# A change to a kernel

A Trainium2 kernel in Tile for eight cores. Each change is traced through the code before it is run; then its result is given, and at the end why.

## The inputs

From the reference program:

~~~python
D_MODEL = 1024
BATCH = 1
SEQ = 512
DEPTH = 1
PLE_DIM = 256
CONV_CH = 512
CONV_WIDTH = 31
ATTN_HEADS = 4
ATTN_HD = 64
ATTN_VD = 2 * ATTN_HD
ATTN_QK = ATTN_HEADS * 2 * ATTN_HD
ATTN_W = ATTN_HEADS * ATTN_VD
POOL_CH = 512
POOL_WINDOWS = (2, 4, 8, 16)
POOL_GROUPS = 4
POOL_GC = POOL_CH // POOL_GROUPS
N_BRANCH = 3
D_FF = 4 * D_MODEL
REL_BUCKETS = 32
REL_MAX_DIST = 128
Q_BLOCK = 128
EPS = 1e-6
IN_SPLITS = (CONV_CH, CONV_CH, ATTN_QK, ATTN_QK, ATTN_W, POOL_CH, N_BRANCH * D_MODEL)
D_IN = CONV_CH * 2 + ATTN_QK * 2 + ATTN_W + POOL_CH + N_BRANCH * D_MODEL
kernel_name = "hybrid_gated_conv_diffattn_pool_block"
_drawn_inputs = setup_float32
def setup_float32(seed: int = 0) -> dict:
    key = jax.random.key(0)
    ks = jax.random.split(key, 32)
    f32 = jnp.float32
    def nrm(k, shape, fan_in):
        return jax.random.normal(k, shape, f32) * (fan_in ** -0.5)
    def gain(k, shape):
        return 1.0 + 0.05 * jax.random.normal(k, shape, f32)
    def small(k, shape):
        return 0.02 * jax.random.normal(k, shape, f32)
    L = DEPTH
    return {
        "x": jax.random.normal(ks[0], (BATCH, SEQ, D_MODEL), f32),
        "p": jax.random.normal(ks[1], (DEPTH, BATCH, SEQ, PLE_DIM), f32),
        "rel_bias": 0.5 * jax.random.normal(ks[2], (REL_BUCKETS, ATTN_HEADS), f32),
        "g_pre_mix": gain(ks[3], (L, D_MODEL)),
        "w_in": nrm(ks[4], (L, D_MODEL, D_IN), D_MODEL),
        "conv_dw_w": nrm(ks[5], (L, CONV_WIDTH, 1, CONV_CH), CONV_WIDTH),
        "conv_dw_b": small(ks[6], (L, CONV_CH)),
        "conv_ln_g": gain(ks[7], (L, CONV_CH)),
        "conv_ln_b": small(ks[8], (L, CONV_CH)),
        "w_conv_out": nrm(ks[9], (L, CONV_CH, D_MODEL), CONV_CH),
        "lam_p": 0.1 * jax.random.normal(ks[10], (L, 4, ATTN_HD), f32),
        "subln_g": gain(ks[11], (L, ATTN_VD)),
        "w_attn_out": nrm(ks[12], (L, ATTN_W, D_MODEL), ATTN_W),
        "pool_w": nrm(ks[13], (L, POOL_GROUPS, POOL_GC, POOL_GC), POOL_GC),
        "pool_scale": gain(ks[14], (L, POOL_CH)),
        "w_pool_out": nrm(ks[15], (L, POOL_CH, D_MODEL), POOL_CH),
        "w_out": nrm(ks[16], (L, D_MODEL, D_MODEL), D_MODEL),
        "g_post_mix": gain(ks[17], (L, D_MODEL)),
        "g_pre_mlp": gain(ks[18], (L, D_MODEL)),
        "w_mlp_in": nrm(ks[19], (L, D_MODEL, D_FF), D_MODEL),
        "w_mlp_out": nrm(ks[20], (L, D_FF, D_MODEL), D_FF),
        "g_post_mlp": gain(ks[21], (L, D_MODEL)),
        "w_ple_proj": nrm(ks[22], (L, PLE_DIM, D_MODEL), PLE_DIM),
        "w_ple_gate": nrm(ks[23], (L, D_MODEL, D_MODEL), D_MODEL),
    }
def setup_float32(seed=0):
    import zlib
    import numpy as np
    out = dict(_drawn_inputs(seed))
    spreads = {}
    factors = {'conv_dw_b': 3.995, 'conv_ln_g': 2.897, 'conv_ln_b': 8.0}
    for name, (base, spread) in spreads.items():
        noise = np.random.default_rng([zlib.crc32(name.encode()), seed]).standard_normal(out[name].shape)
        drawn = base * np.exp(spread * noise) if base else spread * noise
        out[name] = __import__('jax').numpy.asarray(drawn.astype(out[name].dtype))
    for name, factor in factors.items():
        out[name] = (out[name] * factor).astype(out[name].dtype)
    return out
def setup_inputs():
    return {k: jnp.asarray(v).astype(jnp.bfloat16) for k, v in setup_float32(0).items()}
~~~

## The kernel

This version passes the check below. Parts that the changes do not touch are left out, as marked.

~~~python
import ml_dtypes
import numpy as np
import concourse.tile as tile
from concourse import bass, mybir
from concourse.libnrt import PhysicalAddress, get_dma_mask_from_physical
from concourse.replica_groups import logical_to_physical_core_id
BF = mybir.dt.bfloat16
F = mybir.dt.float32
A = mybir.AluOpType
AF = mybir.ActivationFunctionType
AX = mybir.AxisListType
S = 512
D = 1024
EPS = 1e-6
ALL = ("core_a", "core_b", "hbm")
OFF_CA, OFF_CB, OFF_Q, OFF_K, OFF_V, OFF_PU, OFF_GL = 0, 512, 1024, 1536, 2048, 2560, 3072
def input_shard_spec():
    return {
        "x": (None, ALL, None),
        "p": (None, None, ALL, None),
        "rel_bias": (None, ("core_a", "core_b")),
        "pool_scale": (None, ("core_a", "core_b")),
        "conv_dw_w": (None, None, None, ALL),
        "conv_dw_b": (None, ALL),
        "w_mlp_in": (None, None, ALL),
        "w_mlp_out": (None, ALL, None),
    }
def _bucket(n):
    if n < 16:
        return n
    v = np.float32(np.log(np.float32(n) / np.float32(16))) / np.float32(np.log(128 / 16)) * np.float32(16)
    return min(16 + int(v), 31)
# ... lines 33 to 52 left out
    bands = np.zeros((8, 128, 272), np.float32)
    for core in range(8):
# ... lines 55 to 66 left out
def kernel(tc, ins, outs):
    nc = tc.nc
    V, SC, PE, GP, SY = nc.vector, nc.scalar, nc.tensor, nc.gpsimd, nc.sync
# ... lines 70 to 73 left out
    c_dr = nc.inline_tensor(c_np, name="cstb")
    bands_dr = nc.inline_tensor(bands_np, name="bands")
    hank = nc.dram_tensor("hankel", [1, 384], BF, kind="Internal")
    sync_dep = mybir.DependencyInfo(mybir.DependencyClass.Sync, mybir.DependencyReason.DATA)
    with tc.sbuf_pool(name="sb", bufs=1) as sb, tc.psum_pool(name="ps", bufs=8) as ps:
        def bank(nm, dt=F):
            return ps.tile([128, 512 if dt == F else 1024], dt, name=nm, tag="bk")
        def T(nm, shape, dt=BF, **kw):
            return sb.tile(shape, dt, name=nm, **kw)
        def tmp(nm):
            return sb.tile([128, 512], F, name=nm, tag="tmp", bufs=3)
        h_src = [T(f"hs{i}", [128, 128]) for i in range(4)]
        h_all = [T(f"ha{i}", [128, 8, 128]) for i in range(4)]
        g_src, g_all = [T(f"gs{i}", [128, 8, 64]) for i in range(3)], T("g_all", [128, 8, 192])
        u_src, u_all = T("u_src", [128, 8, 64]), T("u_all", [128, 8, 64])
        p_src, p_all = T("p_src", [128, 8, 64]), T("p_all", [128, 8, 64])
        o_src, o_all = T("o_src", [128, 8, 64]), T("o_all", [128, 8, 64])
        x1_src = [T(f"x1s{i}", [128, 128]) for i in range(4)]
        x1_all = [T(f"x1a{i}", [128, 8, 128]) for i in range(4)]
        f_src = [T(f"fs{i}", [128, 8, 128 if i < 3 else 64]) for i in range(5)]
        f_all = [T(f"fa{i}", [128, 8, 128 if i < 3 else 64]) for i in range(5)]
        y_src = [T(f"ys{i}", [128, 256]) for i in range(2)]
        y_all = [T(f"ya{i}", [128, 8, 256]) for i in range(2)]
        recv = [*h_all, g_all, u_all, p_all, o_all, *x1_all, *f_all, *y_all]
        with tc.collective(replica_groups=groups, shared_outs=[r[:] for r in recv], sems=len(recv) + 3) as cc, tc.manual_schedule():
            sems = list(cc.sems)
            def a2a(dst, src):
                sem = sems.pop()
                inc = cc.remote_dma_broadcast_einops(dst[:], src, remote_sem=sem, rearrange="R p S f -> S p R f")
                cc.wait_inc(sem, inc, acquire=[dst[:]])
            def gather(dst, src):
                sem = sems.pop()
                inc = cc.remote_dma_broadcast_einops(dst[:], src, remote_sem=sem, repeat="R p f -> S p R f")
                cc.wait_inc(sem, inc, acquire=[dst[:]])
            def memset(nm, shape, v, dt=BF):
                t = T(nm, shape, dt)
                V.memset(t[:], v)
                return t
            b3 = lambda ap, k: ap.rearrange("p (k t) -> p k t", k=k)
            bc = lambda ap, k: ap.unsqueeze(1).to_broadcast([128, k, 64])
            bt = lambda ap, k: ap.unsqueeze(2).to_broadcast([128, k, 64])
            xo, gpre, csa, oh = T("xo", [128, 512]), T("gpre", [128, 512]), T("csa", [128, 320]), T("oh", [33, 384])
            SY.dma_start(out=xo[:], in_=ins["x"][0].rearrange("t (h c) -> (t h) c", h=2))
            SC.preload_act_table_set("natural_log_exp_and_others")
            SC.dma_start(out=csa[:], in_=a_dr[:, 0:320])
            SC.dma_start(out=gpre[:], in_=bass.AP(ins["g_pre_mix"], 0, [[0, 64], [512, 2], [1, 512]]))
            pid = SY.partition_id()
            ident, e2, e2h = csa[:, 0:128], csa[:, 128:256], csa[:, 256:320]
            eh = memset("eh", [128, 2], -0.5, F)
            eps1 = memset("eps1", [128, 1], EPS, F)
            SC.dma_start(out=oh[:], in_=a_dr[0:33, 320:704])
            up = memset("up", [128, 544], 0.0)
            rel = memset("rel", [33, 1], 1.0)
            taps = memset("taps", [16, 128], 0.0)
            rows = memset("rows", [64, 128], 0.0)
            GP.dma_start(out=rel[0:32, :], in_=ins["rel_bias"][:, :])
            GP.dma_start(out=taps[0:16, 0:64], in_=ins["conv_dw_w"][0, 0:31:2, 0, :])
            GP.dma_start(out=taps[0:15, 64:128], in_=ins["conv_dw_w"][0, 1:31:2, 0, :])
            w_in = ins["w_in"][0].rearrange("(k p) f -> p k f", p=128)
            w_in6 = w_in[:, :, 0:3072].rearrange("p k (c f) -> p k c f", c=6)
            wqk, wc = T("wqk", [128, 8, 2, 64]), T("wc", [128, 8, 2, 64])
            wvp, wgl = T("wvp", [128, 8, 192]), T("wgl", [128, 8, 384])
            cst, bands, hsb = T("cst", [128, 384]), T("bands_sb", [128, 272]), T("hsb", [128, 256])
            anti, e_even, e_odd = cst[:, 0:128], cst[:, 128:256], cst[:, 256:384]
            for i in range(2):
                SY.dma_start(out=wqk[:, :, i, :], in_=w_in6[:, :, 2 + i, bass.ds(pid * 64, 64)])
            for i in range(2):
                SY.dma_start(out=wc[:, :, i, :], in_=w_in6[:, :, i, bass.ds(pid * 64, 64)])
            warm = bank("warm")
            def heat(n):
                for _ in range(n):
                    PE.matmul(warm[:], lhsT=up[:, 0:128], rhs=up[:, 0:512], start=True, stop=True)
            heat(5)
            npow = [0]
            def power(o, i, n, scale=None, after=None):
                npow[0] += 1
                rows_ = o.shape[0]
                v = T(f"pw{npow[0]}", [128, n], F)
                if scale is None:
                    V.tensor_scalar(v[0:rows_, :], i, EPS, None, op0=A.add)
                else:
                    V.tensor_scalar(v[0:rows_, :], i, scale, EPS, op0=A.mult, op1=A.add)
                GP.tensor_tensor(o, v[0:rows_, :], eh[0:rows_, 0:n], op=A.pow)
                if after is not None:
                    V.tensor_scalar(o, o, after, None, op0=A.mult)
            xsq, msh = T("xsq", [128, 512]), T("msh", [128, 1], F)
            SC.activation(xsq[:], xo[:], AF.Square, scale=1.0 / 32, accum_out=msh[:])
            pairf = T("pairf", [128, 128], F)
            V.tensor_copy(pairf[:], e2)
            ms_ps = bank("ms_ps")
            PE.matmul(ms_ps[:, 0:1], lhsT=pairf[:], rhs=msh[:], start=True, stop=True)
            rsx = T("rsx", [128, 1], F)
            SC.activation(rsx[:], ms_ps[:, 0:1], AF.Ln, bias=eps1[:])
            SC.activation(rsx[:], rsx[:], AF.Exp, scale=-0.5)
            xg = T("xg", [128, 512])
            V.tensor_tensor(xg[:], xo[:], gpre[:], op=A.mult)
            dgx = T("dgx", [128, 128])
            V.tensor_scalar(dgx[:], ident, rsx[:], None, op0=A.mult)
            heat(1)
            b_ps = bank("b_ps")
            PE.matmul(b_ps[0:1, 0:384], lhsT=rel[:], rhs=oh[:], start=True, stop=True)
            b_row = T("b_row", [1, 384])
            SC.copy(b_row[:], b_ps[0:1, 0:384])
            SC.dma_start(out=hank[:, :], in_=b_row[:])
            ht_ps = bank("ht_ps")
            for c in range(4):
                PE.matmul(ht_ps[:, c * 128:(c + 1) * 128], lhsT=xg[:, c * 128:(c + 1) * 128], rhs=dgx[:], start=True, stop=True)
            for c in range(4):
                src = ht_ps[:, c * 128:(c + 1) * 128].rearrange("p (t h) -> p h t", h=2)
                dst = h_src[c][:].rearrange("p (h t) -> p h t", h=2)
                if c % 2:
                    SC.copy(dst, src)
                else:
                    hs_ins = V.tensor_copy(dst, src)
            SC.preload_act_table_set("exp_and_others")
            for c in range(4):
                gather(h_all[c], h_src[c][:])
            h_of = lambda k: h_all[k % 4][:, :, (k // 4) * 64:(k // 4) * 64 + 64]
            korder = (0, 4, 1, 5, 2, 6, 3, 7)
            ld = SY.dma_start(out=cst[:], in_=c_dr[:, :])
            tc.add_manual_dep(ld.ins, hs_ins.ins.name, sync_dep, reason="exchanges first")
            SY.dma_start(out=hsb[:], in_=bass.AP(hank, 0, [[1, 128], [1, 256]]))
            SY.dma_start(out=wvp[:, :, 128:192], in_=w_in6[:, :, 5, bass.ds(pid * 64, 64)])
            w_last = SY.dma_start(out=wvp[:, :, 0:128], in_=w_in[:, :, bass.ds((pid // 2) * 128 + OFF_V, 128)])
            pw = T("pw", [64, 128])
            SY.dma_start(out=pw[:], in_=ins["pool_w"][0].rearrange("g c d -> (g c) d")[bass.ds(pid * 64, 64), :])
            SY.dma_start(out=bands[:], in_=bands_dr[bass.ds(pid, 1), :, :].rearrange("a p f -> (a p) f"))
            spot, r0 = {}, 0
            for nm in ("conv_dw_b", "conv_ln_g", "conv_ln_b", "pool_scale", "subln_g", "g_post_mix", "g_pre_mlp", "g_post_mlp"):
                if nm == "conv_dw_b":
                    n = 1
                    GP.dma_start(out=rows[0:1, 0:64], in_=ins[nm][0:1, :])
                else:
                    n = ins[nm].shape[1] // 128
                    GP.dma_start(out=rows[r0:r0 + n, :], in_=ins[nm][0].rearrange("(k p) -> k p", p=128))
                spot[nm] = (r0, r0 + n)
                r0 += n
            lamp = T("lamp", [128, 4, 64])
            GP.dma_start(out=lamp[:].rearrange("p a b -> p (a b)"),
                         in_=ins["lam_p"][0].rearrange("a b -> (a b)").unsqueeze(0).partition_broadcast(128).rearrange("p a f -> p (a f)"))
            p_own = T("p_own", [64, 256])
            for t in y_all:
                GP.memset(t[:], 0.0)
            flight = [w_last]
            def held(ins_, n=3):
                if len(flight) >= n:
                    tc.add_manual_dep(ins_.ins, flight[-n].ins.name, sync_dep, reason="keep the DMA queue short")
                flight.append(ins_)
            def load_w(nm, src, kt, n, step, depth=3):
                w = T(nm, [128, kt, n])
                v = src.rearrange("(k p) f -> p k f", p=128)
                for i in range(0, kt, step):
                    held(SY.dma_start(out=w[:, i:i + step, :], in_=v[:, i:i + step, :]), depth)
                return w
            v_gl = w_in[:, :, bass.ds(pid * 384 + OFF_GL, 384)]
            for i in range(0, 8, 2):
                held(SY.dma_start(out=wgl[:, i:i + 2, :], in_=v_gl[:, i:i + 2, :]), 4)
            wpo = load_w("wpo", ins["w_pool_out"][0], 4, D, 1, 4)
            wco = load_w("wco", ins["w_conv_out"][0], 4, D, 1, 4)
# ... lines 233 to 236 left out
            def load_wo(pieces, after=None, n=3):
                for kk, c in pieces:
                    ld = SY.dma_start(out=wo[:, kk:kk + 4, c:c + 256], in_=wo_v[:, kk:kk + 4, c:c + 256])
                    if after is not None:
                        tc.add_manual_dep(ld.ins, after.ins.name, sync_dep, reason="exchanges first")
                    after = None
                    held(ld, n)
# ... lines 244 to 246 left out
            def load_gate(r, n=3):
                for k in r:
                    held(SY.dma_start(out=wpg[:, k, :], in_=wpg_v[:, k, :]), n)
            def load_rest(after):
                w2_v = ins["w_mlp_out"][0].rearrange("(k p) f -> p k f", p=128)
                for k in (4, 6):
                    ld = SY.dma_start(out=w1[:, k:k + 2, :], in_=w1_v[:, k:k + 2, :])
                    if k == 4:
                        tc.add_manual_dep(ld.ins, after.ins.name, sync_dep, reason="exchanges first")
                    held(ld)
                for k in range(4):
                    held(SY.dma_start(out=w2[:, k, :], in_=w2_v[:, k, :]))
                load_gate(range(1, 8))
            qT, kT = memset("qT", [128, S], 0.0), memset("kT", [128, S], 0.0)
            neg512, ones1 = memset("neg512", [128, 128], -1.0 / 512), memset("ones1", [128, 128], 1.0)
            c512, c128 = memset("c512", [128, 1], 1.0 / 512), memset("c128", [128, 1], 1.0 / 128)
# ... lines 263 to 268 left out
            V.tensor_copy(wt[:], tp_ps[:, 0:16])
            dg = T("dg", [128, 16, 64])
            V.tensor_tensor(dg[:], e2h.unsqueeze(1).to_broadcast([128, 16, 64]),
                            wt[:].unsqueeze(2).to_broadcast([128, 16, 64]), op=A.mult)
            xT_ps = bank("xT_ps", BF)
            for c in range(4):
                PE.transpose(xT_ps[:, c * 128:(c + 1) * 128], xo[:, c * 128:(c + 1) * 128], ident)
            xT = T("xT", [128, 512])
            V.tensor_copy(xT[:].rearrange("p (h c t) -> p c h t", h=2, c=4), xT_ps[:, 0:512].rearrange("p (c t h) -> p c h t", h=2, c=4))
            heat(1)
            def block(t, w, m0, m1, r):
                for i in r:
                    PE.matmul(t[:], lhsT=w[:, korder[i], m0:m1], rhs=h_of(korder[i]), start=i == 0, stop=i == 7)
            wqk_f, wc_f = wqk[:].rearrange("p k c f -> p k (c f)"), wc[:].rearrange("p k c f -> p k (c f)")
            qk, cab = bank("qk"), bank("cab")
            for w, t, r in ((wqk_f, qk, (0, 2)), (wc_f, cab, (0, 2)), (wqk_f, qk, (2, 8))):
                block(t, w, 0, 128, range(*r))
            SC.activation(qT[0:64, :], qk[0:64, :], AF.Copy, scale=0.125)
            V.tensor_copy(kT[0:64, :], qk[64:128, :])
            block(cab, wc_f, 0, 128, range(2, 8))
            nm, pr, sm, rc, dgi, s_ps = {}, {}, {}, {}, {}, {}
            def scores(i):
                n = (i + 1) * 128
                s_ps[i] = s = bank("s_ps")
                PE.matmul(s[:, 0:n], lhsT=qT[:, i * 128:(i + 1) * 128], rhs=kT[:, 0:n], start=True, stop=False)
                if i:
                    PE.matmul(s[:, n - 256:n], lhsT=anti, rhs=hsb[:], start=False, stop=True)
                else:
                    PE.matmul(s[:, 0:128], lhsT=anti, rhs=hsb[:, 128:256], start=False, stop=True)
            def rowmax(i):
                n = (i + 1) * 128
                nm[i] = T(f"nm{i}", [128, 1], F)
                V.tensor_reduce(nm[i][:], s_ps[i][:, 0:n], axis=AX.X, op=A.max, negate=True)
            def expo(i):
                n = (i + 1) * 128
                pr[i], sm[i] = T(f"pr{i}", [128, n]), T(f"sm{i}", [128, 1], F)
                SC.activation(pr[i][:], s_ps[i][:, 0:n], AF.Exp, bias=nm[i][:], accum_out=sm[i][:])
            def recip(i):
                rc[i], dgi[i] = T(f"rc{i}", [128, 1], F), T(f"dg{i}", [128, 128])
                V.reciprocal(rc[i][:], sm[i][:])
                V.tensor_scalar(dgi[i][:], ident, rc[i][:], None, op0=A.mult)
            for i in (3, 2, 1, 0):
                scores(i)
            cth = T("cth", [64, S])
            SC.activation(cth[:], cab[64:128, :], AF.Tanh, scale=0.5)
            rowmax(3)
            expo(3)
            V.scalar_tensor_tensor(up[0:64, 30:542], cth[:], 1.0, cab[0:64, :], op0=A.add, op1=A.mult)
            V.tensor_copy(up[64:128, 29:541], up[0:64, 30:542])
            for i in (2, 1, 0):
                rowmax(i)
                expo(i)
                recip(i + 1)
            vp = T("vp", [128, 4, 192])
            vps = {}
            def vp_mm(t):
                vps[t] = bank("vp_ps")
                for i, k in enumerate(korder):
                    for hh in range(2):
                        PE.matmul(vps[t][hh * 64:hh * 64 + 64, 0:192], lhsT=h_of(k)[:, 2 * t + hh, :], rhs=wvp[:, k, :], start=i == 0, stop=i == 7)
            vp_mm(0)
            rt_ps = bank("rt_ps", BF)
            PE.transpose(rt_ps[:, 0:64], rows[:], ident[0:64, 0:64])
            vp_mm(1)
            recip(0)
            cols = T("cols", [128, 64], F)
            V.tensor_copy(cols[:], rt_ps[:, 0:64])
            V.tensor_copy(vp[:, 0, :], vps[0][:, 0:192])
            V.tensor_copy(vp[:, 1, :], vps[1][:, 0:192])
            col = lambda nm: cols[:, spot[nm][0]:spot[nm][1]]
            cv = bank("cv")
            for j in range(16):
                h2 = (j % 2) * 64
                PE.matmul(cv[h2:h2 + 64, :], lhsT=dg[:, j, :], rhs=up[:, 2 * j:2 * j + 512], start=j < 2, stop=j >= 14)
            SC.activation(u_src[:].rearrange("p s t -> p (s t)"), cv[:], AF.Identity, bias=col("conv_dw_b"))
            a2a(u_all, u_src[:])
            lngh, g08 = T("lngh", [128, 8], F), T("g08", [128, 1], F)
            V.tensor_scalar(lngh[:], cols[:, spot["conv_ln_g"][0]:spot["conv_ln_b"][1]], 0.5, None, op0=A.mult)
            V.tensor_scalar(g08[:], col("subln_g"), 0.8, None, op0=A.mult)
            lprod, lsum = T("lprod", [128, 2, 64], F), T("lsum", [128, 2], F)
            V.tensor_tensor(lprod[:], lamp[:, 0:4:2, :], lamp[:, 1:4:2, :], op=A.mult)
            V.reduce_sum(lsum[:], lprod[:], axis=AX.X)
            lexp, nlam = T("lexp", [128, 2], F), T("nlam", [128, 1], F)
            SC.activation(lexp[:], lsum[:], AF.Exp)
            V.tensor_scalar(nlam[:], lexp[:, 1:2], lexp[:, 0:1], -0.2, op0=A.subtract, op1=A.add)
            pts, pt = {}, {}
            def p_mm(i):
                pts[i] = bank("pt_ps")
                for j in range(i + 1):
                    PE.matmul(pts[i][:, j * 128:(j + 1) * 128], lhsT=pr[i][:, j * 128:(j + 1) * 128], rhs=dgi[i][:], start=True, stop=True)
            def p_ev(i):
                n = (i + 1) * 128
                pt[i] = T(f"pt{i}", [128, n])
                if i % 2:
                    SC.copy(pt[i][:], pts[i][:, 0:n])
                else:
                    V.tensor_copy(pt[i][:], pts[i][:, 0:n])
            o_ps = bank("o_ps")
            def pv(i):
                for j in range(i + 1):
                    PE.matmul(o_ps[:, i * 128:(i + 1) * 128], lhsT=vp[:, j, 0:128], rhs=pt[i][:, j * 128:(j + 1) * 128], start=j == 0, stop=j == i)
            p_mm(3)
            p_ev(3)
            vp_mm(2)
            V.tensor_copy(vp[:, 2, :], vps[2][:, 0:192])
            p_mm(2)
            p_ev(2)
            vp_mm(3)
            V.tensor_copy(vp[:, 3, :], vps[3][:, 0:192])
            p_mm(1)
            p_ev(1)
            p_mm(0)
            p_ev(0)
            pv(2)
            pv(1)
            pv(0)
            pv(3)
            usum = T("usum", [128, 64])
            with nc.allow_low_precision("mean operand"):
                V.tensor_reduce(usum[:], u_all[:].rearrange("p r t -> p t r"), axis=AX.X, op=A.add)
            V.tensor_copy(o_src[:].rearrange("p s t -> p (s t)"), o_ps[:])
            a2a(o_all, o_src[:])
            pp = bank("pp")
            for j in range(4):
                bd = bands[:, 0:128] if j else bands[:, 144:272]
                PE.matmul(pp[0:64, j * 128:(j + 1) * 128], lhsT=vp[:, j, 128:192], rhs=bd, start=True, stop=j == 0)
                if j:
                    PE.matmul(pp[0:64, j * 128:j * 128 + 16], lhsT=vp[:, j - 1, 128:192], rhs=bands[:, 128:144], start=False, stop=True)
            p_mix = T("p_mix", [64, 512])
            SC.copy(p_mix[:], pp[0:64, :])
            def bcast(nm, r, by=None):
                d = T(nm + "_d", [64, 64])
                V.tensor_scalar(d[:], ident[0:64, 0:64], r, None, op0=A.mult)
                t = bank(nm)
                PE.matmul(t[:, 0:64], lhsT=by[:] if by is not None else ones1[0:64, :], rhs=d[:], start=True, stop=True)
                return t[:, 0:64]
            gl = {}
            def gate_mm(i, r):
                if i not in gl:
                    gl[i] = bank("gl")
                block(gl[i], wgl, i * 128, (i + 1) * 128, r)
            def gate_act(i):
                act = SC.activation(g_src[i][:], gl[i][:].rearrange("p (s t) -> p s t", s=8), AF.Tanh, scale=0.5)
                sem, dst = sems.pop(), g_all[:, :, i * 64:(i + 1) * 64]
                inc = cc.remote_dma_broadcast_einops(dst, g_src[i][:], remote_sem=sem, rearrange="R p S f -> S p R f")
                cc.wait_inc(sem, inc, acquire=[dst])
                return act
            gate_mm(0, range(4))
            p2 = bank("p2")
            PE.matmul(p2[:], lhsT=pw[:], rhs=p_mix[:], start=True, stop=True)
            SC.activation(p_src[:].rearrange("p s t -> p (s t)"), p2[:], AF.Copy, scale=col("pool_scale"))
            a2a(p_all, p_src[:])
            xc = bank("xc")
            for i in range(4):
                o = xc[:, i * 64:(i + 1) * 64]
                PE.matmul(o, lhsT=e_even, rhs=u_all[:, 2 * i, :], start=True, stop=False)
                PE.matmul(o, lhsT=e_odd, rhs=u_all[:, 2 * i + 1, :], start=False, stop=False)
                PE.matmul(o, lhsT=neg512[:], rhs=usum[:], start=False, stop=True)
            sqc, xcs = T("sqc", [128, 256]), T("xcs", [128, 256], F)
# ... lines 428 to 473 left out
            def project(t, w, act, kt, r=range(8), d0=0):
                for d in r:
                    for k in range(kt):
                        PE.matmul(t[:, (d - d0) * 64:(d - d0 + 1) * 64], lhsT=w[:, k, d * 128:(d + 1) * 128], rhs=act[:, k * 64:(k + 1) * 64], start=k == 0, stop=k == kt - 1)
# ... lines 478 to 495 left out
            def gated(i, m, o, t):
                V.tensor_tensor(m[:, hf[i]], gates[:, o + i * 256:o + 256 + i * 256], t, op=A.mult)
            def plus(i, o, a, b):
                V.tensor_tensor(o[:, hf[i]], a[:, hf[i]], b[:, hf[i]], op=A.add)
# ... lines 500 to 511 left out
            def mo_stat(q):
                for k in (2 * q, 2 * q + 1):
                    PE.matmul(ss[:, 0:64], lhsT=c1024b[:], rhs=msq[:, k * 64:(k + 1) * 64], start=k == 0, stop=k == 7)
            def mo_mm(q, ks):
                for k in ks:
                    for d in (2 * q, 2 * q + 1):
                        PE.matmul(mo[q][:, (d % 2) * 64:(d % 2) * 64 + 64], lhsT=wo[:, k, d * 128:(d + 1) * 128], rhs=mg[:, k * 64:(k + 1) * 64], start=k == 0 and d % 2 == 0, stop=k == 7 and d % 2 == 1)
            def w1_gain(r):
                for k in r:
                    V.tensor_scalar(w1[:, k, :], w1[:, k, :], col("g_pre_mlp")[:, k:k + 1], None, op0=A.mult)
# ... lines 522 to 546 left out
            for k in range(2):
                for hh in range(2):
                    PE.matmul(pj[hh * 64:hh * 64 + 64, :], lhsT=pT[:, k * 64:(k + 1) * 64], rhs=wpp[:, k, hh * 512:(hh + 1) * 512], start=k == 0, stop=k == 1)
            for i in range(4):
                sl = slice(i * 128, (i + 1) * 128)
                V.tensor_tensor(b3(t1[:, sl], 2), b3(mgp[:, sl], 2), bc(r1b[:], 2), op=A.mult)
                x1_ins = V.tensor_tensor(x1_src[i][:], t1[:, sl], xT[:, sl], op=A.add)
                gather(x1_all[i], x1_src[i][:])
            load_rest(x1_ins)
            w1_gain(range(2, 4))
            SC.activation(pjs[:], pj[:], AF.Copy, scale=0.5)
            x1g = tmp("x1g")
            def x1_gate(r):
                for k in r:
                    for hh in range(2):
                        PE.matmul(x1g_ps[hh * 64:hh * 64 + 64, :], lhsT=blk(x1_src, k), rhs=wpg[:, k, hh * 512:(hh + 1) * 512], start=k == 0, stop=k == 7)
            x1g_ps = bank("x1g_ps")
            x1_gate(range(1))
            x1t_ps, s2 = bank("x1t_ps", BF), bank("s2")
            def x1_tr(r):
                for k in r:
                    hh = (k // 4) * 64
                    PE.transpose(x1t_ps[hh:hh + 64, (k % 4) * 128:(k % 4 + 1) * 128], blk(x1_src, k), ident)
            x1_tr(range(4))
            for i in range(4):
                SC.activation(x1sq[:, i * 128:(i + 1) * 128], x1_src[i][:], AF.Square)
            xs2 = xcs
            GP.tensor_tensor(xs2[:], x1sq[:, 0:256], x1sq[:, 256:512], op=A.add)
            for n in (128, 64):
                GP.tensor_tensor(xs2[:, 0:n], xs2[:, 0:n], xs2[:, n:2 * n], op=A.add)
            SC.preload_act_table_set("exp_and_others")
            a_sb = T("a_sb", [128, 4, 512])
            hid = [bank(f"hid{b}") for b in range(4)]
            def h_mm(b, k):
                rhs = x1_all[k // 2][:, :, (k % 2) * 64:(k % 2) * 64 + 64]
                PE.matmul(hid[b][:], lhsT=w1[:, k, b * 128:(b + 1) * 128], rhs=rhs, start=k == 0, stop=k == 7)
            for k in range(4):
                for b in range(4):
                    h_mm(b, k)
                if k == 1:
                    x1_tr(range(4, 8))
            V.tensor_tensor(c1[:], x1t_ps[:, 0:512], pjs[:], op=A.add)
            w1_gain(range(4, 8))
            for b in range(4):
                for k in range(4, 8):
                    h_mm(b, k)
                rl = sb.tile([128, 512], BF, name="rl", bufs=2)
                SC.activation(rl[:], hid[b][:], AF.Relu)
                V.tensor_tensor(a_sb[:, b, :], rl[:], rl[:], op=A.mult)
            for hh in (0, 64):
                PE.matmul(s2[hh:hh + 64, 0:1], lhsT=xs2[:, 0:64], rhs=c1024f[:], start=True, stop=True)
            v2, e3 = T("v2", [128, 1], F), T("e3", [128, 1], F)
            V.tensor_scalar(v2[:], s2[:, 0:1], EPS, None, op0=A.add)
            V.scalar_tensor_tensor(e3[:], v2[:], EPS, v2[:], op0=A.mult, op1=A.mult)
            fsq, fg = T("fsq", [128, 512]), T("fg", [128, 512])
            fsum = {}
# ... lines 603 to 621 left out
            def f_red(i):
                n = 64 * len(pieces[i])
                if i < 4:
                    t = T("fsum", [128, 128], F, bufs=2)
                    V.tensor_reduce(t[:, 0:n], f_all[i][:].rearrange("p r f -> p f r"), axis=AX.X, op=A.add)
                else:
                    t = bank("fsum")
                    for r in range(8):
                        PE.matmul(t[:, 0:n], lhsT=ident, rhs=f_all[i][:, r, :], start=r == 0, stop=r == 7)
                fst[i] = t
            def f_post(i):
                n, o, t = 64 * len(pieces[i]), pieces[i][0] * 64, fst[i]
                SC.activation(fsq[:, o:o + n], t[:, 0:n], AF.Square)
                V.tensor_tensor(b3(fg[:, o:o + n], n // 64), b3(t[:, 0:n], n // 64), bt(col("g_post_mlp")[:, pieces[i][0]:pieces[i][-1] + 1], n // 64), op=A.mult)
            def f_stat(i):
                for k in pieces[i]:
                    for hh in (0, 64):
                        PE.matmul(s3[hh:hh + 64, 0:1], lhsT=fsq[:, k * 64:(k + 1) * 64], rhs=c1024[:], start=k == 0, stop=k == 7)
            def f_gate(i, halves=(0, 1)):
                for q in halves:
                    for k in pieces[i]:
                        for hh in range(2):
                            c = hh * 512 + q * 256
                            PE.matmul(fgg[q][hh * 64:hh * 64 + 64, 0:256], lhsT=fg[:, k * 64:(k + 1) * 64], rhs=wpg[:, k, c:c + 256], start=k == 0, stop=k == 7)
            def f_tr(i):
                for k in pieces[i]:
                    hh = (k // 4) * 64
                    PE.transpose(fgt[hh:hh + 64, (k % 4) * 128:(k % 4 + 1) * 128], fg[:, k * 64:(k + 1) * 64], ident)
            def f_use(i):
                f_stat(i)
                f_gate(i)
                f_tr(i)
# ... lines 654 to 679 left out
            v3, r3 = T("v3", [128, 1], F), T("r3", [128, 1], F)
            V.tensor_scalar(v3[:], s3[:, 0:1], e3[:], None, op0=A.add)
            GP.tensor_tensor(r3[:], v3[:], eh[:, 0:1], op=A.pow)
            f_tr(4)
            x1_gate(range(4, 8))
            for q in range(2):
                SC.copy(x1g[:, q * 256:(q + 1) * 256], x1g_ps[:, q * 256:(q + 1) * 256])
                for i in (3, 4):
                    f_gate(i, (q,))
            pre, gt, pr2, x2 = tmp("pre"), T("gt", [128, 512]), T("pr2y", [128, 512]), T("x2", [128, 512])
            fs_ = m3
            hv = [slice(0, 256), slice(256, 512)]
            for i, sl in enumerate(hv):
                SC.activation(fs_[:, sl], fgt[:, sl], AF.Copy, scale=r3[:])
                GP.tensor_tensor(x2[:, sl], fs_[:, sl], c1[:, sl], op=A.add)
                V.scalar_tensor_tensor(pre[:, sl], fgg[i][:, 0:256], r3[:], x1g[:, sl], op0=A.mult, op1=A.add)
            ov = out[0].rearrange("(r t) (h n) -> h t r n", t=64, h=2)
            for i, sl in enumerate(hv):
                SC.activation(gt[:, sl], pre[:, sl], AF.Tanh, scale=0.5)
                V.tensor_tensor(pr2[:, sl], gt[:, sl], pjs[:, sl], op=A.mult)
                V.tensor_tensor(y_src[i][:], pr2[:, sl], x2[:, sl], op=A.add)
            y_sems = [sems.pop() for _ in range(2)]
            for arm in tc.SwitchCoreId([mybir.EngineType.Pool], n=256):
                me = arm.logical % 8
                core = [PhysicalAddress.from_phys(logical_to_physical_core_id(arm.logical - me + r, arm.node_id_4), node_id=arm.node_id_4) for r in range(8)]
                masks = [get_dma_mask_from_physical(c.phys, core[0].phys) for c in core]
                for i in range(2):
                    if me:
                        cc.remote_dma(y_all[i][:, me, :], y_src[i][:], remote_sem=y_sems[i], pid=core[0].pnc, routing_id=core[0].rid, dma_engine_mask=masks[me])
                    else:
                        cc.wait_inc(y_sems[i], sum(bin(m).count("1") for m in masks[1:]), acquire=[y_all[i][:]])
            for i, sl in enumerate(hv):
                for hh in range(2):
                    GP.dma_start(out=out[0, 0:64, hh * 512 + sl.start:hh * 512 + sl.stop], in_=y_src[i][hh * 64:hh * 64 + 64, :])
            for i, sl in enumerate(hv):
                for hh in range(2):
                    (SC if hh else SY).dma_start(out=ov[hh][:, 1:8, sl], in_=y_all[i][hh * 64:hh * 64 + 64, 1:8, :])
~~~

## The check

Each version is built for the chip and then run in the instruction-level simulator with its race detector on. The run must end, and the outputs must be finite and agree with the reference within bounds. A version can fail by a data race, a semaphore race, a deadlock, NaN or inf, wrong values, a read of memory that it has not written, or a refusal by the build. The simulator fills memory that was never written with NaN and refuses most reads of bytes that still belong to an earlier tile. Tile gives a tile its slot at its first write; tiles of one tag take their slots in the order in which the code first writes them, while other ready work may be reordered; a deadlock over slots is found when the kernel is built. The race detector takes semaphore waits and drains, with what follows from them, as order. Queue order serves between TensorE's matmuls and transposes, except in the row-tile case below; on another engine it does not order a compute instruction's write after an earlier compute instruction's read, whatever the distance. It also counts as data races, when nothing orders them, two engines on one PSUM bank and 32-partition quadrant, reads included; two matmuls from different row tiles of one tiling mode into one bank and quadrant; and two Pool instructions in which different Q7 cores both read or both write the same 16 partitions, the cores being counted from each operand's start partition. A wait on an engine's compute instruction covers its earlier compute instructions. Most reads of SBUF or PSUM bytes last written under another tensor's name are refused, padding included.

## Change 1, to the kernel above

~~~diff
--- before.py
+++ after.py
@@ -94,7 +94,8 @@
         f_all = [T(f"fa{i}", [128, 8, 128 if i < 3 else 64]) for i in range(5)]
         y_src = [T(f"ys{i}", [128, 256]) for i in range(2)]
         y_all = [T(f"ya{i}", [128, 8, 256]) for i in range(2)]
-        recv = [*h_all, g_all, u_all, p_all, o_all, *x1_all, *f_all, *y_all]
+        vp, vw = T("vp", [128, 2, 4, 64]), T("vw", [128, 2, 4, 64])
+        recv = [vp, *h_all, g_all, u_all, p_all, o_all, *x1_all, *f_all, *y_all]
         with tc.collective(replica_groups=groups, shared_outs=[r[:] for r in recv], sems=len(recv) + 3) as cc, tc.manual_schedule():
             sems = list(cc.sems)
             def a2a(dst, src):
@@ -109,6 +110,11 @@
                 t = T(nm, shape, dt)
                 V.memset(t[:], v)
                 return t
+            def arms():
+                for arm in tc.SwitchCoreId([mybir.EngineType.Pool], n=256):
+                    me = arm.logical % 8
+                    core = [PhysicalAddress.from_phys(logical_to_physical_core_id(arm.logical - me + r, arm.node_id_4), node_id=arm.node_id_4) for r in range(8)]
+                    yield me, core, lambda i, j: get_dma_mask_from_physical(core[i].phys, core[j].phys)
             b3 = lambda ap, k: ap.rearrange("p (k t) -> p k t", k=k)
             bc = lambda ap, k: ap.unsqueeze(1).to_broadcast([128, k, 64])
             bt = lambda ap, k: ap.unsqueeze(2).to_broadcast([128, k, 64])
@@ -126,13 +132,14 @@
             rel = memset("rel", [33, 1], 1.0)
             taps = memset("taps", [16, 128], 0.0)
             rows = memset("rows", [64, 128], 0.0)
+            V.memset(y_all[0][:], 0.0)
             GP.dma_start(out=rel[0:32, :], in_=ins["rel_bias"][:, :])
             GP.dma_start(out=taps[0:16, 0:64], in_=ins["conv_dw_w"][0, 0:31:2, 0, :])
             GP.dma_start(out=taps[0:15, 64:128], in_=ins["conv_dw_w"][0, 1:31:2, 0, :])
             w_in = ins["w_in"][0].rearrange("(k p) f -> p k f", p=128)
             w_in6 = w_in[:, :, 0:3072].rearrange("p k (c f) -> p k c f", c=6)
             wqk, wc = T("wqk", [128, 8, 2, 64]), T("wc", [128, 8, 2, 64])
-            wvp, wgl = T("wvp", [128, 8, 192]), T("wgl", [128, 8, 384])
+            wvp, wgl = T("wvp", [128, 8, 128]), T("wgl", [128, 8, 384])
             cst, bands, hsb = T("cst", [128, 384]), T("bands_sb", [128, 272]), T("hsb", [128, 256])
             anti, e_even, e_odd = cst[:, 0:128], cst[:, 128:256], cst[:, 256:384]
             for i in range(2):
@@ -193,8 +200,8 @@
             ld = SY.dma_start(out=cst[:], in_=c_dr[:, :])
             tc.add_manual_dep(ld.ins, hs_ins.ins.name, sync_dep, reason="exchanges first")
             SY.dma_start(out=hsb[:], in_=bass.AP(hank, 0, [[1, 128], [1, 256]]))
-            SY.dma_start(out=wvp[:, :, 128:192], in_=w_in6[:, :, 5, bass.ds(pid * 64, 64)])
-            w_last = SY.dma_start(out=wvp[:, :, 0:128], in_=w_in[:, :, bass.ds((pid // 2) * 128 + OFF_V, 128)])
+            SY.dma_start(out=wvp[:, :, 0:64], in_=w_in6[:, :, 4, bass.ds(pid * 64, 64)])
+            w_last = SY.dma_start(out=wvp[:, :, 64:128], in_=w_in6[:, :, 5, bass.ds(pid * 64, 64)])
             pw = T("pw", [64, 128])
             SY.dma_start(out=pw[:], in_=ins["pool_w"][0].rearrange("g c d -> (g c) d")[bass.ds(pid * 64, 64), :])
             SY.dma_start(out=bands[:], in_=bands_dr[bass.ds(pid, 1), :, :].rearrange("a p f -> (a p) f"))
@@ -212,8 +219,6 @@
             GP.dma_start(out=lamp[:].rearrange("p a b -> p (a b)"),
                          in_=ins["lam_p"][0].rearrange("a b -> (a b)").unsqueeze(0).partition_broadcast(128).rearrange("p a f -> p (a f)"))
             p_own = T("p_own", [64, 256])
-            for t in y_all:
-                GP.memset(t[:], 0.0)
             flight = [w_last]
             def held(ins_, n=3):
                 if len(flight) >= n:
@@ -275,6 +280,7 @@
                 PE.transpose(xT_ps[:, c * 128:(c + 1) * 128], xo[:, c * 128:(c + 1) * 128], ident)
             xT = T("xT", [128, 512])
             V.tensor_copy(xT[:].rearrange("p (h c t) -> p c h t", h=2, c=4), xT_ps[:, 0:512].rearrange("p (c t h) -> p c h t", h=2, c=4))
+            V.memset(y_all[1][:], 0.0)
             heat(1)
             def block(t, w, m0, m1, r):
                 for i in r:
@@ -283,9 +289,10 @@
             qk, cab = bank("qk"), bank("cab")
             for w, t, r in ((wqk_f, qk, (0, 2)), (wc_f, cab, (0, 2)), (wqk_f, qk, (2, 8))):
                 block(t, w, 0, 128, range(*r))
-            SC.activation(qT[0:64, :], qk[0:64, :], AF.Copy, scale=0.125)
-            V.tensor_copy(kT[0:64, :], qk[64:128, :])
-            block(cab, wc_f, 0, 128, range(2, 8))
+            SC.copy(kT[0:64, :], qk[64:128, :])
+            for lo, hi in ((384, 512), (0, 384)):
+                SC.activation(qT[0:64, lo:hi], qk[0:64, lo:hi], AF.Copy, scale=0.125)
+            block(cab, wc_f, 0, 128, range(2, 6))
             nm, pr, sm, rc, dgi, s_ps = {}, {}, {}, {}, {}, {}
             def scores(i):
                 n = (i + 1) * 128
@@ -307,50 +314,49 @@
                 rc[i], dgi[i] = T(f"rc{i}", [128, 1], F), T(f"dg{i}", [128, 128])
                 V.reciprocal(rc[i][:], sm[i][:])
                 V.tensor_scalar(dgi[i][:], ident, rc[i][:], None, op0=A.mult)
-            for i in (3, 2, 1, 0):
+            scores(3)
+            block(cab, wc_f, 0, 128, range(6, 8))
+            for i in (2, 1, 0):
                 scores(i)
             cth = T("cth", [64, S])
+            rowmax(3)
             SC.activation(cth[:], cab[64:128, :], AF.Tanh, scale=0.5)
-            rowmax(3)
             expo(3)
+            def v_mm(t):
+                vps = bank("vp_ps")
+                for i, k in enumerate(korder):
+                    for hh in range(2):
+                        PE.matmul(vps[hh * 64:hh * 64 + 64, 0:128], lhsT=h_of(k)[:, 2 * t + hh, :], rhs=wvp[:, k, :], start=i == 0, stop=i == 7)
+                V.tensor_copy(vw[:, :, t, :], vps[:, 0:128].rearrange("p (a b) -> p a b", a=2))
             V.scalar_tensor_tensor(up[0:64, 30:542], cth[:], 1.0, cab[0:64, :], op0=A.add, op1=A.mult)
             V.tensor_copy(up[64:128, 29:541], up[0:64, 30:542])
-            for i in (2, 1, 0):
-                rowmax(i)
-                expo(i)
-                recip(i + 1)
-            vp = T("vp", [128, 4, 192])
-            vps = {}
-            def vp_mm(t):
-                vps[t] = bank("vp_ps")
-                for i, k in enumerate(korder):
-                    for hh in range(2):
-                        PE.matmul(vps[t][hh * 64:hh * 64 + 64, 0:192], lhsT=h_of(k)[:, 2 * t + hh, :], rhs=wvp[:, k, :], start=i == 0, stop=i == 7)
-            vp_mm(0)
+            v_mm(0)
+            rowmax(2)
+            expo(2)
+            v_mm(1)
+            recip(3)
+            rowmax(1)
+            expo(1)
+            v_mm(2)
+            recip(2)
+            v_mm(3)
+            v_sem = sems.pop()
+            for me, core, mask in arms():
+                half = lambda r: vp[:, r % 2, :, :].rearrange("p a b -> p (a b)")
+                own = vw[:, 0, :, :].rearrange("p a b -> p (a b)")
+                mate = me ^ 1
+                cc.remote_dma(half(me), own, remote_sem=v_sem, pid=core[mate].pnc, routing_id=core[mate].rid, dma_engine_mask=mask(me, mate))
+                GP.tensor_copy(half(me), own)
+                cc.wait_inc(v_sem, bin(mask(mate, me)).count("1"), acquire=[half(mate)])
+            rowmax(0)
+            expo(0)
+            recip(1)
+            recip(0)
             rt_ps = bank("rt_ps", BF)
             PE.transpose(rt_ps[:, 0:64], rows[:], ident[0:64, 0:64])
-            vp_mm(1)
-            recip(0)
             cols = T("cols", [128, 64], F)
             V.tensor_copy(cols[:], rt_ps[:, 0:64])
-            V.tensor_copy(vp[:, 0, :], vps[0][:, 0:192])
-            V.tensor_copy(vp[:, 1, :], vps[1][:, 0:192])
             col = lambda nm: cols[:, spot[nm][0]:spot[nm][1]]
-            cv = bank("cv")
-            for j in range(16):
-                h2 = (j % 2) * 64
-                PE.matmul(cv[h2:h2 + 64, :], lhsT=dg[:, j, :], rhs=up[:, 2 * j:2 * j + 512], start=j < 2, stop=j >= 14)
-            SC.activation(u_src[:].rearrange("p s t -> p (s t)"), cv[:], AF.Identity, bias=col("conv_dw_b"))
-            a2a(u_all, u_src[:])
-            lngh, g08 = T("lngh", [128, 8], F), T("g08", [128, 1], F)
-            V.tensor_scalar(lngh[:], cols[:, spot["conv_ln_g"][0]:spot["conv_ln_b"][1]], 0.5, None, op0=A.mult)
-            V.tensor_scalar(g08[:], col("subln_g"), 0.8, None, op0=A.mult)
-            lprod, lsum = T("lprod", [128, 2, 64], F), T("lsum", [128, 2], F)
-            V.tensor_tensor(lprod[:], lamp[:, 0:4:2, :], lamp[:, 1:4:2, :], op=A.mult)
-            V.reduce_sum(lsum[:], lprod[:], axis=AX.X)
-            lexp, nlam = T("lexp", [128, 2], F), T("nlam", [128, 1], F)
-            SC.activation(lexp[:], lsum[:], AF.Exp)
-            V.tensor_scalar(nlam[:], lexp[:, 1:2], lexp[:, 0:1], -0.2, op0=A.subtract, op1=A.add)
             pts, pt = {}, {}
             def p_mm(i):
                 pts[i] = bank("pt_ps")
@@ -363,22 +369,30 @@
                     SC.copy(pt[i][:], pts[i][:, 0:n])
                 else:
                     V.tensor_copy(pt[i][:], pts[i][:, 0:n])
+            p_mm(3)
+            p_ev(3)
+            cv = bank("cv")
+            for j in range(16):
+                h2 = (j % 2) * 64
+                PE.matmul(cv[h2:h2 + 64, :], lhsT=dg[:, j, :], rhs=up[:, 2 * j:2 * j + 512], start=j < 2, stop=j >= 14)
+            for i in (2, 1, 0):
+                p_mm(i)
+                p_ev(i)
+            SC.activation(u_src[:].rearrange("p s t -> p (s t)"), cv[:], AF.Identity, bias=col("conv_dw_b"))
+            a2a(u_all, u_src[:])
+            lngh, g08 = T("lngh", [128, 8], F), T("g08", [128, 1], F)
+            V.tensor_scalar(lngh[:], cols[:, spot["conv_ln_g"][0]:spot["conv_ln_b"][1]], 0.5, None, op0=A.mult)
+            V.tensor_scalar(g08[:], col("subln_g"), 0.8, None, op0=A.mult)
+            lprod, lsum = T("lprod", [128, 2, 64], F), T("lsum", [128, 2], F)
+            V.tensor_tensor(lprod[:], lamp[:, 0:4:2, :], lamp[:, 1:4:2, :], op=A.mult)
+            V.reduce_sum(lsum[:], lprod[:], axis=AX.X)
+            lexp, nlam = T("lexp", [128, 2], F), T("nlam", [128, 1], F)
+            SC.activation(lexp[:], lsum[:], AF.Exp)
+            V.tensor_scalar(nlam[:], lexp[:, 1:2], lexp[:, 0:1], -0.2, op0=A.subtract, op1=A.add)
             o_ps = bank("o_ps")
             def pv(i):
-                for j in range(i + 1):
-                    PE.matmul(o_ps[:, i * 128:(i + 1) * 128], lhsT=vp[:, j, 0:128], rhs=pt[i][:, j * 128:(j + 1) * 128], start=j == 0, stop=j == i)
-            p_mm(3)
-            p_ev(3)
-            vp_mm(2)
-            V.tensor_copy(vp[:, 2, :], vps[2][:, 0:192])
-            p_mm(2)
-            p_ev(2)
-            vp_mm(3)
-            V.tensor_copy(vp[:, 3, :], vps[3][:, 0:192])
-            p_mm(1)
-            p_ev(1)
-            p_mm(0)
-            p_ev(0)
+                for j, h in [(j, h) for j in range(i + 1) for h in range(2)]:
+                    PE.matmul(o_ps[h * 64:h * 64 + 64, i * 128:(i + 1) * 128], lhsT=vp[:, h, j, :], rhs=pt[i][:, j * 128:(j + 1) * 128], start=j == 0, stop=j == i)
             pv(2)
             pv(1)
             pv(0)
@@ -391,9 +405,9 @@
             pp = bank("pp")
             for j in range(4):
                 bd = bands[:, 0:128] if j else bands[:, 144:272]
-                PE.matmul(pp[0:64, j * 128:(j + 1) * 128], lhsT=vp[:, j, 128:192], rhs=bd, start=True, stop=j == 0)
+                PE.matmul(pp[0:64, j * 128:(j + 1) * 128], lhsT=vw[:, 1, j, :], rhs=bd, start=True, stop=j == 0)
                 if j:
-                    PE.matmul(pp[0:64, j * 128:j * 128 + 16], lhsT=vp[:, j - 1, 128:192], rhs=bands[:, 128:144], start=False, stop=True)
+                    PE.matmul(pp[0:64, j * 128:j * 128 + 16], lhsT=vw[:, 1, j - 1, :], rhs=bands[:, 128:144], start=False, stop=True)
             p_mix = T("p_mix", [64, 512])
             SC.copy(p_mix[:], pp[0:64, :])
             def bcast(nm, r, by=None):
@@ -699,15 +713,12 @@
                 V.tensor_tensor(pr2[:, sl], gt[:, sl], pjs[:, sl], op=A.mult)
                 V.tensor_tensor(y_src[i][:], pr2[:, sl], x2[:, sl], op=A.add)
             y_sems = [sems.pop() for _ in range(2)]
-            for arm in tc.SwitchCoreId([mybir.EngineType.Pool], n=256):
-                me = arm.logical % 8
-                core = [PhysicalAddress.from_phys(logical_to_physical_core_id(arm.logical - me + r, arm.node_id_4), node_id=arm.node_id_4) for r in range(8)]
-                masks = [get_dma_mask_from_physical(c.phys, core[0].phys) for c in core]
+            for me, core, mask in arms():
                 for i in range(2):
                     if me:
-                        cc.remote_dma(y_all[i][:, me, :], y_src[i][:], remote_sem=y_sems[i], pid=core[0].pnc, routing_id=core[0].rid, dma_engine_mask=masks[me])
+                        cc.remote_dma(y_all[i][:, me, :], y_src[i][:], remote_sem=y_sems[i], pid=core[0].pnc, routing_id=core[0].rid, dma_engine_mask=mask(me, 0))
                     else:
-                        cc.wait_inc(y_sems[i], sum(bin(m).count("1") for m in masks[1:]), acquire=[y_all[i][:]])
+                        cc.wait_inc(y_sems[i], sum(bin(mask(r, 0)).count("1") for r in range(1, 8)), acquire=[y_all[i][:]])
             for i, sl in enumerate(hv):
                 for hh in range(2):
                     GP.dma_start(out=out[0, 0:64, hh * 512 + sl.start:hh * 512 + sl.stop], in_=y_src[i][hh * 64:hh * 64 + 64, :])
~~~

### Trace

1. Hunks in order.
 - `vp`, `vw` are declared early as [128,2,4,64] and `vp` joins `recv`, so the semaphore count grows by one.
 - `arms()` is a generator around `tc.SwitchCoreId`.
 - The zeroing of `y_all` moves from `GP.memset` to two `V.memset` calls.
 - `wvp` shrinks to 128 columns and its two loads change.
 - The `kT`/`qT` evacuations go to ScalarE, with `qT` in two column pieces.
 - `block(cab…)` is split around `scores(3)`, and the `rowmax`/`expo`/`recip` order changes.
 - `vp_mm` becomes `v_mm` into `vw`. A pairwise exchange on `v_sem` fills `vp`.
 - The `cv` convolution and the small V/SC work move after `p_mm(3)`.
 - `pv` uses two column halves, and `pp` reads `vw[:, 1, …]`.
 - The `y` switch is rewritten over `arms()`.

2. Weights and columns. Before, `wvp[:, :, 0:128]` held V columns from `(pid // 2) * 128 + OFF_V`. Now `w_in6[:, :, 4, bass.ds(pid * 64, 64)]` starts at 4·512 + 64·pid = 2048 + 64·pid, and OFF_V is 2048. For pid 5 that is 320..383 of V. Its head is 256..383, so this is the odd half. For pid 4 it is 256..319, the even half. Together a pair covers its head exactly. The pool columns come from chunk 5, as before, and land in `wvp` columns 64:128.

3. `v_mm`. For t=0, k=0, hh=0 the matmul takes 64 tokens and 128 columns into `vps[0:64, 0:128]`; hh=1 goes to partitions 64:128. The flags are start at i=0 and stop at i=7 on both halves. They lie in different quadrants, so neither start clears the other's bits. The copy `vps[:, 0:128].rearrange("p (a b) -> p a b", a=2)` into `vw[:, :, t, :]` has shape [128,2,64] on both sides. After t=3 every byte of `vw` is written, a=0 being V and a=1 pool.

4. Is the exchange addressed correctly? Core 4: mate is 5, `half(4)` is `vp[:, 0]`, and the send goes to core 5's `vp[:, 0]`. Core 5 sends to core 4's `vp[:, 1]`. Locally, core 4 copies `own` to `vp[:, 0]` and acquires `half(5)`, which is `vp[:, 1]`. The local copy and the arriving write never share bytes. Both operands are [128,256] bf16, the shape of the passing `y_all[i][:, me, :]` transfer. The Pool copy reads and writes SBUF only, which is legal. `pid`, `routing_id` and mask all name the mate as destination.

5. Semaphore value. Core 4 waits for `bin(mask(5, 4)).count("1")`, and core 5 sends with `mask(me, mate)` = mask(5, 4). The amounts agree, by the same accounting as the sum over `masks[1:]` in the old `y` code. Only the mate increments this core's `v_sem`, once. Is there a spare semaphore? `recv` had 4+4+4+5+2 = 19 tensors, so 22 semaphores. The visible and evident uses are 4 h, 3 gates, u, p, o, 4 x1, 5 f, 2 y = 21, the f sends being in omitted lines. Now there are 23 for 22 uses.

6. Can the pair block each other? In every arm the send is issued before `cc.wait_inc`. The send needs `vw`, which needs `v_mm(3)`, which needs `h_all`, already gathered from all eight cores. Nothing before the send waits for `v_sem`. If the builder also makes the local copy wait for the send to end, that wait still depends only on the transfer. No cycle appears.

7. Readers of `vp`. `pv` reads both halves on TensorE. One half comes from the Pool copy and the other from the acquire in the same switch. Dependencies out of a switch that holds an acquire already serve the final `y_all` stores, where only core 0's arm acquires. The remaining question is whether a tensor written differently by arm is tracked. Both halves are touched in each arm (one copied, one acquired), so a reader after the switch must follow both. `pp` reads `vw` only, ordered by the V copies.

8. `arms()` closure. `mask` captures the generator's `core`, and every call happens before the next iteration rebinds it. In the `y` switch `mask(me, 0)` equals the old `masks[me]`, and the sum over r=1..7 equals the old sum. The loops run to exhaustion, so the switch closes.

9. `y_all` zeroing. The old order was Pool memset, then later sends. Could a peer's write to core 0 now meet the memset? `V.memset(y_all[0][:], 0.0)` precedes the V copies into `h_src[0]` and `h_src[2]`, whose gathers wait on V, and such a wait covers earlier V instructions. Peers send `y` only after receiving those. `y_all[1]` is zeroed before the `o_src` copy on V, whose a2a reaches all peers. Both are ordered well before the first `y` send. Slots never sent on other cores are still zero for the final stores.

10. `kT`/`qT`. `SC.copy(kT[0:64, :], qk[64:128, :])` moves partitions as `cth` from `cab[64:128, :]` already does. The `qT` pieces 384:512 and 0:384 tile all 512 columns. Rows 64:128 stay zero from the memsets. `scores(3)` reads `qT` 384:512, the first piece; the others read the second. `qk` now has a single reading engine.

11. `cab` accumulates i=0,1, then 2..5, then 6,7, with start at 0 and stop at 7. `scores(3)` lies between but in its own bank, so its start leaves `cab`'s bits alone.

12. Softmax order. V and SC run rowmax/expo 3, 2, 1, 0. `recip(3)` follows `expo(3)`, `recip(2)` follows `expo(2)`, and `recip(1)` and `recip(0)` follow `expo(0)`. Each `dgi` exists before its `p_mm`.

13. PSUM slots, eight of tag `bk`. The first-write order is qk, cab, s3, s2, s1, s0, vp0, vp1, vp2, vp3, rt, pt3, cv, pt2, pt1, pt0, o, pp. As a ring: vp2 takes qk's slot, freed by ScalarE. vp3 takes cab's, freed by the `up` operation after `cth`. rt takes s3's, pt3 s2's, cv s1's and pt2 s0's, each freed by its `expo`. pt1, pt0, o and pp take those of vp0..vp3, freed by V copies. If `warm` still held one slot, every request would move one tile later: vp1 takes qk's, vp2 cab's, vp3 s3's, rt s2's, pt3 s1's, cv s0's, pt2 vp0's. Each freeing read still stands earlier in its own queue and needs no later matmul. `cv` is read by `u_src` after `p_ev(1)`, long before its slot returns.

14. Could ScalarE or V stall in a loop there? The `u_src` activation needs `cols`, which V copies after `recip(0)` from the `rt` transpose, ahead of `p_mm(3)` on TensorE. `p_ev(2)` on V needs `p_mm(2)`, whose inputs are done. All of these edges point backwards.

15. `pv` numerics. For i=3, j=0, `vp[:, 0, 0, :]` goes to `o_ps[0:64]` and `vp[:, 1, 0, :]` to `o_ps[64:128]`, with start at j=0 and stop at j=3 in each half. Row order is V column h·64+b, as before. K is 128 for both, so these are column tiles, not different row tiles. The Trainium skill says column tiles may access one bank at disjoint partitions, and start clears only the written quadrants. Finished groups in other columns keep their data.

16. Space. `vp`+`vw` take 2048 bytes against 1536, while `wvp` gives back 1024 per partition, so the total falls by 512. The moved `lngh`, `g08` and `nlam` are still made before the visible point of use, and `conv_dw_b` still has `cols` first. Lines 428 to 473 and `f_mm` are left out; nothing in the diff alters them.

17. Weighing: the riskiest new access is `pv`'s read of `vp`, whose halves come from a Pool copy and a remote write inside per-core arms. It closes with `cc.wait_inc(v_sem, …, acquire=[half(mate)])` beside `GP.tensor_copy(half(me), own)`. No fault was found in values, slots, semaphores or order. What remains uncertain is the builder's handling of a second switch and of a local write to a remote destination's bytes. The forecast is a pass.

Verdict before the run: it passes the check (chance of passing: 77 in 100).

### Result

The version passed the check.

## Why change 1 passed

A near version failed with a data race:

~~~text
concourse.bass_interp.WorkerRaceCondition: Worker process crashed during simulation: 1 (exit code 1)
Worker 1 raised bass_rust.RaceCondition: Multi-core race on ya0_138: prior op issued by core 0, current op issued by core 2 (detected on core 0)
WRITE(ya0_138) without proper synchronization with prior op WRITE(ya0_138) which is core 0 Pool instruction #24, but this WRITE is only synchronized with core 0 Pool instructions through #23.
Prior Instruction I-1723 :  PL Memset out=[dt.bfloat16@ya0_138_set:[[2048, 128], [1, 2048]]] mode=Const constant=0  update:S[Pool_88]++1 layer=timed_kernel
[cut]
~~~

From that version to this one:

~~~diff
--- before.py
+++ after.py
@@ -133,4 +133,5 @@
             taps = memset("taps", [16, 128], 0.0)
             rows = memset("rows", [64, 128], 0.0)
+            V.memset(y_all[0][:], 0.0)
             GP.dma_start(out=rel[0:32, :], in_=ins["rel_bias"][:, :])
             GP.dma_start(out=taps[0:16, 0:64], in_=ins["conv_dw_w"][0, 0:31:2, 0, :])
@@ -280,4 +281,5 @@
             xT = T("xT", [128, 512])
             V.tensor_copy(xT[:].rearrange("p (h c t) -> p c h t", h=2, c=4), xT_ps[:, 0:512].rearrange("p (c t h) -> p c h t", h=2, c=4))
+            V.memset(y_all[1][:], 0.0)
             heat(1)
             def block(t, w, m0, m1, r):
@@ -587,6 +589,4 @@
             for n in (128, 64):
                 GP.tensor_tensor(xs2[:, 0:n], xs2[:, 0:n], xs2[:, n:2 * n], op=A.add)
-            for t in y_all:
-                GP.memset(t[:], 0.0)
             SC.preload_act_table_set("exp_and_others")
             a_sb = T("a_sb", [128, 4, 512])
~~~

The tightest place is the zeroing of `y_all`, because peers later write `y_all[i][:, me, :]` on core 0. A peer's write must be ordered after core 0's zeroing, and only something core 0 sends can carry that order.

The near version's message shows what happens otherwise. Core 2's write was synchronized with core 0's Pool through #23, while the `GP.memset` of `ya0_138` was Pool #24. There `GP.memset(t[:], 0.0)` stood after the last `xs2` adds (#23 is likely the last of them). No later Pool result that peers wait for is printed; `r3` stays local.

Here `V.memset(y_all[0][:], 0.0)` stands before the V copies into `h_src[0]` and `h_src[2]`, and `V.memset(y_all[1][:], 0.0)` before the V copy into `o_src`. `gather` and `a2a` send those tiles to all eight cores. The check's rule decides: a wait on an engine's compute instruction covers its earlier compute instructions. Every peer's y send descends from that data.

In the passing kernel the Pool memset stood early, and likely a later Pool `pow` feeding the `x1_src` exchange covered it; those lines are partly left out.

On a chip. No chip run of this version is shown, and a pass in the simulator leaves that open.

The trace in hindsight. The forecast was right. Step 9 decided it: it put both V memsets before V results that reach every peer, which is exactly the order the near version's Pool memset lacked. No step that the result rests on is false, but two statements are wrong in detail. Step 16 speaks of a visible point of use for `lngh`, `g08` and `nlam`, and none is printed. Step 17 speaks of a local write to a remote destination's bytes, while by step 4 the Pool copy and the arriving write share only the tile `vp`, never bytes. Recounted: 19 `recv` tensors gave 22 semaphores, now 20 give 23 for 22 uses; space falls by 512 bytes. The `f` uses in step 5 rest on left-out lines, and step 7's tracking across arms was partly a guess. The pass settles step 17's doubts in the simulator: the second switch, and the Pool copy beside the remote write into `vp`. Step 17 named `vp` as riskiest, while the near run failed on `y_all`.

To carry over. When the clearing of a buffer that peers write moves to another engine or place, find a later compute instruction of that same engine whose result feeds data sent to every writing peer before its write; without one, or a wait or drain that orders the clear before something sent to those peers, the clear is unordered with the remote write.
